# Three gated linear-recurrence branches, output projection, residual and RMS norm

A Trainium2 kernel in Tile, and a series of changes to it. Each change is traced through the code, then its result is given.

The kernel splits inputs and weights into `F32R` high and low parts and forms each input projection on PE as three accumulated matmuls over eight K blocks. DVE and ACT evacuate the sums into operands for four hg heads, four gla heads in two pairs, and two mLSTM pairs. `Weave` runs one `projections` generator and many chains against a modelled clock, and the order in which it steps them is the order in which PE gets its instructions. Each PSUM pool has two slots, mirrored for `ptree`, `ptr` and `po` by the tags `"pt"`, `"tp"` and `"po"`, while lists such as `outs`, `trees` and `states_done` hold chains back until earlier work has been issued. Ten of the twelve branch outputs go through `ydram`, two stay in SBUF, and a last loop projects them, adds `x` and normalises.

## The kernel

This version passes the check below.

~~~python
from contextlib import ExitStack
import concourse.bass as bass
import concourse.tile as tile
from concourse import mybir
from concourse._compat import with_exitstack
F32 = mybir.dt.float32
F32R = mybir.dt.float32r
U8 = mybir.dt.uint8
AF = mybir.ActivationFunctionType
OP = mybir.AluOpType
PS = bass.MemoryType.PSUM
T = 1024
D = 1024
C = 128
NC = T // C
KC = D // 128
EPS = 1e-6
LEVELS = (1, 2, 4, 8, 16, 32, 64)
def piece_columns():
    p = []
    for h in range(4):
        p.append((f"f{h}", "nt", 512 + 128 * h))
        p.append((f"q{h}", "nt", 128 * h))
        p.append((f"z{h}", "nt", 1536 + 128 * h))
    for r in range(2):
        p.append((f"v{r}", "tn", 1024 + 256 * r))
        p.append((f"gq{r}", "nt", 2048 + 128 * r))
        p.append((f"gk{r}", "nt", 2304 + 128 * r))
        p.append((f"gv{r}", "tn", 2560 + 256 * r))
        p.append((f"mq{r}", "nt", 3600 + 128 * r))
        p.append((f"mk{r}", "nt", 3856 + 128 * r))
        p.append((f"mv{r}", "tn", 4112 + 256 * r))
        p.append((f"mo{r}", "tn", 4632 + 256 * r))
    for h in range(4):
        p.append((f"gz{h}", "nt", 3088 + 128 * h))
        p.append((f"mz{h}", "nt", 5144 + 128 * h))
    return p
PIECES = piece_columns()
WIDX, BIDX, VIDX = {}, {}, {}
NW = 0
for _n, _k, _c in PIECES:
    if _n == "v0":
        WIDX[_n] = None
    else:
        WIDX[_n] = NW
        NW += 1 if _k == "nt" else 2
    if _k == "nt":
        BIDX[_n] = len(BIDX)
    else:
        VIDX[_n] = len(VIDX)
NB = len(BIDX)
NV = len(VIDX)
ODD = 24
WIDE = 256 + ODD
KSPLIT = ((0, 3), (3, 6), (6, 8))
PC_NW, PC_B = 0, KC
PC_LB = PC_B + NB
PC_BA = PC_LB + 4
PC_CW = PC_BA + 2
PC_CB = PC_CW + 16
PC_YW = PC_CB + 4
NPC = PC_YW + 12
LAG = 1.5
HELD = 1e9
class Weave:
    def __init__(self, tags):
        self.now, self.chains = 0.0, []
        self.slots = {t: [0.0] * n for t, n in tags.items()}
    def start(self, chain, after=0.0):
        self.chains.append([self.now + after, None, chain])
    def ready(self, want):
        return want is None or (min(self.slots[want]) <= self.now if isinstance(want, str) else want())
    def run(self, work):
        need = None
        while work is not None or self.chains:
            c = next((c for c in self.chains if c[0] <= self.now and self.ready(c[1])), None)
            if c is not None:
                if isinstance(c[1], str):
                    s = self.slots[c[1]]
                    s[s.index(min(s))] = HELD
                c[1] = None
                r = next(c[2], False)
                if r is False:
                    self.chains.remove(c)
                elif not isinstance(r, tuple):
                    c[1] = r
                else:
                    self.now += r[0]
                    c[0] = self.now + r[1]
                    if len(r) > 2:
                        s = self.slots[r[2]]
                        s[s.index(HELD)] = self.now + r[3]
            elif work is not None and self.ready(need):
                r = next(work, False)
                need = None
                if r is False:
                    work = None
                elif callable(r):
                    need = r
                else:
                    self.now += r
            else:
                times = [c[0] for c in self.chains] + [min(s) for s in self.slots.values()]
                self.now = min(t for t in times if self.now < t < HELD)
@with_exitstack
def kernel_body(ctx: ExitStack, tc: tile.TileContext, x, xt, wt, wide, cols, vbias, wa2, wout, fw, masks, sel,
                      ident_in, out):
    nc = tc.nc
    const = ctx.enter_context(tc.tile_pool(name="const", bufs=1))
    big = ctx.enter_context(tc.tile_pool(name="big", bufs=5))
    fp = ctx.enter_context(tc.tile_pool(name="fp", bufs=3))
    wk = ctx.enter_context(tc.tile_pool(name="wk", bufs=2))
    ht = ctx.enter_context(tc.tile_pool(name="ht", bufs=16))
    wp = ctx.enter_context(tc.tile_pool(name="wp", bufs=2))
    pmain = ctx.enter_context(tc.tile_pool(name="pmain", bufs=2, space=PS))
    ptree = ctx.enter_context(tc.tile_pool(name="ptree", bufs=2, space=PS))
    ptr = ctx.enter_context(tc.tile_pool(name="ptr", bufs=2, space=PS))
    po = ctx.enter_context(tc.tile_pool(name="po", bufs=2, space=PS))
    pc = const.tile([128, NPC], F32, name="pc")
    ident = const.tile([128, 128], F32, name="ident")
    mk = const.tile([128, 5, 64], U8, name="mk")
    dc = const.tile([128, 2, NC, 32], F32, name="dc")
    sl = const.tile([128, 512], F32R, name="sl")
    wa = const.tile([128, 256], F32R, name="wa")
    RX = const.tile([128, T], F32R, name="RX")
    RSB = const.tile([128, T], F32, name="RSB")
    rs = const.tile([128, NC], F32, name="rs")
    att = const.tile([128, 2, NC, C], F32, name="att")
    neg = const.tile([128, C], F32, name="neg")
    lb = const.tile([128, 12], F32, name="lb")
    mhalf = const.tile([128, 8], F32, name="mhalf")
    nc.vector.memset(mhalf, -0.5)
    def load_consts():
        mf = fp.tile([128, 80], F32, name="f")
        nc.sync.dma_start(mf, masks)
        nc.vector.tensor_copy(mk.rearrange("p l (c x) -> p l c x", x=16),
                              mf.rearrange("p (l x) -> p l x", x=16)[:, :, None].to_broadcast([128, 5, 4, 16]))
        nc.gpsimd.memset(dc, 0.0)
        st = fp.tile([128, 512], F32, name="f")
        nc.sync.dma_start(st, sel)
        nc.vector.tensor_copy(sl, st)
        st = fp.tile([128, 256], F32, name="f")
        nc.sync.dma_start(st, wa2)
        nc.vector.memset(wa.bitcast(F32), 0.0)
        nc.vector.tensor_copy(wa[0:96], st[0:96])
        nc.vector.tensor_sub(wa[64:96], st[64:96], wa[64:96].bitcast(F32))
        nc.gpsimd.memset(RX.bitcast(F32), 0.0)
        nc.gpsimd.memset(att, 0.0)
        nc.gpsimd.memset(neg, 0.0)
        nc.gpsimd.affine_select(neg, neg, pattern=[[1, C]], compare_op=OP.is_ge, fill=-1e30, base=0, channel_multiplier=-1)
    bq = const.tile([128, 2], F32, name="bq")
    def lower_bound():
        l0 = pc[:, PC_LB:PC_LB + 4]
        nc.vector.tensor_sub(lb[:, 0:4], l0, l0)
        nc.scalar.activation(lb[:, 4:8], lb[:, 0:4], AF.Exp)
        nc.vector.reciprocal(lb[:, 8:12], lb[:, 4:8])
        nc.vector.tensor_mul(lb[:, 4:8], lb[:, 4:8], lb[:, 8:12])
        nc.vector.tensor_sub(lb[:, 0:4], lb[:, 4:8], lb[:, 4:8])
        nc.vector.tensor_scalar(lb[:, 4:8], lb[:, 0:4], -1.0, 1.0, op0=OP.mult, op1=OP.add)
        for r in range(2):
            nc.vector.tensor_scalar(bq[:, r:r + 1], bcol(f"gq{r}"), 0.125, None, op0=OP.mult)
    def bcol(name):
        return pc[:, PC_B + BIDX[name]:PC_B + BIDX[name] + 1]
    def rstd_of(ss, n, dst):
        nc.gpsimd.tensor_scalar(dst, ss, 1.0 / n, EPS, op0=OP.mult, op1=OP.add)
        nc.gpsimd.tensor_tensor(dst, dst, mhalf[:, 0:dst.shape[1]], op=OP.pow)
    def load_w(src, parts=1, steps=None):
        raw = wp.tile([128, 1024], F32, name="wraw", bufs=2)
        hi = wp.tile([128, 1024], F32R, name="whi", bufs=3)
        lo = wp.tile([128, 1024], F32R, name="wlo", bufs=3)
        n = src.shape[1] // parts
        def part(i):
            s = slice(i * n, i * n + n)
            nc.sync.dma_start(raw[:, s], src[:, s])
            nc.scalar.activation(hi[:, s], raw[:, s], AF.Copy)
            nc.vector.tensor_sub(lo[:, s], raw[:, s], hi[:, s].bitcast(F32))
        for i in range(parts):
            if steps is None:
                part(i)
            else:
                steps.append(lambda i=i: part(i))
        return hi, lo
    HI = [ht.tile([128, T], F32R, name="hT") for _ in range(KC)]
    LO = [ht.tile([128, T], F32R, name="hT") for _ in range(KC)]
    def build_h(k, parts=1, steps=None):
        xr = fp.tile([128, T], F32, name="f")
        w = pc[:, PC_NW + k:PC_NW + k + 1]
        n = T // parts
        def part(i):
            s = slice(i * n, i * n + n)
            nc.sync.dma_start(xr[:, s], xt[k][:, s])
            nc.scalar.activation(HI[k][:, s], xr[:, s], AF.Copy, scale=w)
            nc.vector.scalar_tensor_tensor(LO[k][:, s], xr[:, s], w, HI[k][:, s].bitcast(F32), op0=OP.mult, op1=OP.subtract)
        for i in range(parts):
            if steps is None:
                part(i)
            else:
                steps.append(lambda i=i: part(i))
    ss = const.tile([128, NC], F32, name="ss")
    def row_scale(half):
        for i in range(4 * half, 4 * half + 4):
            xr = fp.tile([128, D], F32, name="f")
            nc.sync.dma_start(xr, x[i * 128:(i + 1) * 128, :])
            nc.scalar.activation(xr, xr, AF.Square, accum_out=ss[:, i:i + 1])
        hs = slice(4 * half, 4 * half + 4)
        rstd_of(ss[:, hs], D, rs[:, hs])
        p = ptr.tile([128, 512], F32, name="tp")
        for j in range(4):
            nc.tensor.transpose(p[:, j * 128:(j + 1) * 128], rs[:, 4 * half + j:4 * half + j + 1].to_broadcast([128, 128]), ident)
        nc.scalar.activation(RSB[:, 512 * half:512 * half + 512], p, AF.Copy)
    def proj_first(pieces):
        first = []
        ws = [load_w(wt[WIDX[pieces[0][0]]], 2, first)]
        build_h(0, 2, first)
        for i in (0, 2, 3, 1):
            first[i]()
        ps = [[pl.tile([128, 512], F32, name=nm) for _ in range(2)] for pl, nm in ((pmain, "pm"), (po, "po"), (ptree, "pt"))]
        done = [0, 0, 0]
        for k in range(KC):
            if k:
                build_h(k)
            if 0 < k < 3:
                ws.append(load_w(wt[WIDX[pieces[k][0]]]))
            if k == KC - 1:
                row_scale(0)
                row_scale(1)
            for i, (hi, lo) in enumerate(ws):
                for kk in range(done[i], k + 1):
                    ks = slice(128 * kk, 128 * kk + 128)
                    for half in range(2):
                        s = slice(512 * half, 512 * half + 512)
                        nc.tensor.matmul(ps[i][half], hi[:, ks], HI[kk][:, s], start=kk == 0, stop=False)
                        nc.tensor.matmul(ps[i][half], hi[:, ks], LO[kk][:, s], start=False, stop=False)
                        nc.tensor.matmul(ps[i][half], lo[:, ks], HI[kk][:, s], start=False, stop=kk == KC - 1)
                done[i] = k + 1
        for (_, dst, evac), pp in zip(pieces, ps):
            for half in range(2):
                nc.vector.tensor_mul(dst(half), pp[half], RSB[:, 512 * half:512 * half + 512])
                evac(half)
    def nt_half(hi, lo, s):
        p = pmain.tile([128, 512], F32, name="pm")
        for k in range(KC):
            ks = slice(128 * k, 128 * k + 128)
            nc.tensor.matmul(p, hi[:, ks], HI[k][:, s], start=k == 0, stop=False)
            nc.tensor.matmul(p, hi[:, ks], LO[k][:, s], start=False, stop=False)
            nc.tensor.matmul(p, lo[:, ks], HI[k][:, s], start=False, stop=k == KC - 1)
            yield 0.65
        return p
    def proj_nt(name, dst, evac):
        hi, lo = load_w(wt[WIDX[name]])
        for half in range(2):
            s = slice(512 * half, 512 * half + 512)
            p = yield from nt_half(hi, lo, s)
            nc.vector.tensor_mul(dst(half), p, RSB[:, s])
            evac(half)
    def proj_tn(name, evac):
        n, w = WIDE if name == "v0" else 256, []
        vb = wk.tile([128, WIDE], F32, name="vb", bufs=1)
        v = vbias[VIDX[name]]
        nc.sync.dma_start(vb[:, :n], bass.AP(tensor=v.tensor, offset=v.offset, ap=[[0, 128], [1, n]]))
        if name == "v0":
            for k0, k1 in KSPLIT:
                t = load_w(wide[:, k0 * WIDE:k1 * WIDE])
                w += [(t, k - k0) for k in range(k0, k1)]
        else:
            for a in range(2):
                t = load_w(wt[WIDX[name] + a])
                w += [(t, k) for k in range(4)]
        for c in range(NC):
            p = pmain.tile([128, 512], F32, name="pm")[:, :n]
            ts = slice(c * 128, (c + 1) * 128)
            for k in range(KC):
                (hi, lo), kk = w[k]
                ks = slice(n * kk, n * kk + n)
                nc.tensor.matmul(p, HI[k][:, ts], hi[:, ks], start=k == 0, stop=False)
                nc.tensor.matmul(p, HI[k][:, ts], lo[:, ks], start=False, stop=False)
                nc.tensor.matmul(p, LO[k][:, ts], hi[:, ks], start=False, stop=k == KC - 1)
                yield 0.32
            evac(c, p, vb)
    def scaled(dst, p, c, b):
        nc.vector.scalar_tensor_tensor(dst, p, rs[:, c:c + 1], b, op0=OP.mult, op1=OP.add)
    def proj_v(name, odd=None):
        V = big.tile([128, NC, 2, 130], F32, name="big")
        hv = lambda a: a.rearrange("p (h v) -> p h v", h=2)
        def ev(c, p, vb):
            scaled(V[:, c, :, 0:128], hv(p[:, 0:256]), c, hv(vb[:, 0:256]))
            if odd is not None:
                scaled(odd[:, c, :], p[:, 256:], c, vb[:, 256:])
        yield from proj_tn(name, ev)
        return V
    def z_piece(name):
        z = wk.tile([128, 1 + T], F32, name="zg")
        zs = lambda half: z[:, 1 + 512 * half:513 + 512 * half]
        def evac(half):
            nc.scalar.activation(zs(half), zs(half), AF.Silu, bias=bcol(name))
            if half:
                nc.gpsimd.tensor_copy(z[:, 0:1], z[:, T:T + 1])
        return z, (name, zs, evac)
    def proj_z(name):
        z, piece = z_piece(name)
        yield from proj_nt(*piece)
        return z
    def tree(Q, K, F, A, dA, nh, half, done):
        hs = slice(4 * half, 4 * half + 4)
        s = slice(512 * half, 512 * half + 512)
        Qc = Q[:, :, s].rearrange("p h (c t) -> p h c t", c=4)
        Kc = K.rearrange("p (c t) -> p c t", c=NC)[:, hs]
        def quads(rhs, n):
            p = ptree.tile([128, 512], F32, name="pt")
            pv = p[:, 0:nh * 4 * n].rearrange("p (h c x) -> p h c x", h=nh, c=4)
            for c in range(4):
                for a in range(0, 128, 32):
                    nc.tensor.matmul(pv[a:a + 32, :, c, :], Kc[:, c, a:a + 32], rhs(c, a), start=True, stop=True)
            return p[:, 0:nh * 4 * n].rearrange("p (h x) -> p h x", h=nh)
        cost = 0.5 + 0.2 * (nh - 1)
        lag = 0.9 + 0.5 * (nh - 1)
        for li, g in enumerate(LEVELS):
            nb = 512 // (2 * g)
            bq = 32 // (2 * g)
            Qr = Q[:, :, s].rearrange("p h (n two g) -> p h n two g", two=2, g=g)
            Kr = K[:, s].rearrange("p (n two g) -> p n two g", two=2, g=g)
            Fr = F[:, s].rearrange("p (n two g) -> p n two g", two=2, g=g)
            tl = Fr[:, :, 0, g - 1:g]
            tr = Fr[:, :, 1, g - 1:g]
            yield "pt"
            if g <= 16:
                p = quads(lambda c, a: Qr[:, :, c * 4 * bq + a // 32 * bq:c * 4 * bq + (a // 32 + 1) * bq, 1, :], 16)
                dr = dA[:, :, hs, :].rearrange("p h c (n two g) -> p h (c n) two g", two=2, g=g)
                nc.vector.copy_predicated(dr[:, :, :, 1, :],
                                          mk[:, li, :].rearrange("p (n g) -> p n g", g=g)[:, None]
                                          .to_broadcast([128, nh, 64 // g, g]),
                                          p.rearrange("p h (n g) -> p h n g", g=g))
            else:
                p = ptree.tile([128, 512], F32, name="pt")
                pv = p[:, 0:nh * 4 * g].rearrange("p (h c x) -> p h c x", h=nh, c=4)
                for c in range(4):
                    for a in range(0, 128, 2 * g):
                        nc.tensor.matmul(pv[a:a + g, :, c, :], Kc[:, c, a:a + g], Qc[:, :, c, a + g:a + 2 * g],
                                         start=True, stop=True)
                for a in range(0, 128, 2 * g):
                    nc.scalar.activation(A[a:a + g, :, hs, a + g:a + 2 * g], pv[a:a + g], AF.Copy)
            tlb = tl[:, None].to_broadcast([128, nh, nb, g]) if nh > 1 else tl.to_broadcast([128, nb, g])
            qd = Qr[:, :, :, 1, :] if nh > 1 else Qr[:, 0, :, 1, :]
            nc.vector.tensor_tensor(qd, qd, tlb, op=OP.mult)
            nc.vector.tensor_tensor(Kr[:, :, 0, :], Kr[:, :, 0, :], tr.to_broadcast([128, nb, g]), op=OP.mult)
            nc.vector.tensor_tensor(tr, tr, tl, op=OP.mult)
            if g == 16:
                for a in range(0, 128, 32):
                    nc.scalar.activation(A[a:a + 32, :, hs, a:a + 32], dA[a:a + 32, :, hs], AF.Copy)
            yield cost, lag + 0.2 + LAG, "pt", 1.0
        done.append(half)
    yend = const.tile([128, 8], F32, name="yend")
    ydram = tc.dram_tile([10, 128, T], F32, name="ydram")
    def finish_half(o, osb, z, yi, half, first, cost):
        p = yield from norm_transposed(o, osb, cost, "po", 3.0)
        yield lambda: not half or yi in first
        y = wk.tile([128, 513], F32, name="y")
        nc.vector.scalar_tensor_tensor(y[:, 0:512], p, pc[:, PC_YW + yi:PC_YW + yi + 1], z[:, 512 * half:512 * half + 512],
                                       op0=OP.mult, op1=OP.mult)
        if half:
            nc.gpsimd.tensor_copy(y[:, 512:513], yend[:, yi:yi + 1])
            nc.sync.dma_start(ydram[yi, :, 511:T], y)
        else:
            first.append(yi)
            nc.gpsimd.tensor_copy(yend[:, yi:yi + 1], y[:, 0:1])
            nc.sync.dma_start(ydram[yi, :, 0:511], y[:, 1:512])
        yield 0.44, 0.0, "tp", 1.2
    def norm_transposed(o, osb, *held):
        st = wk.tile([128, 8], F32, name="st", bufs=4)
        sq = wk.tile([128, 128], F32, name="sq")
        for j in range(4):
            nc.scalar.activation(sq, o[:, j, :], AF.Square, accum_out=st[:, j:j + 1])
        rstd_of(st[:, 0:4], 128, st[:, 4:8])
        for j in range(4):
            nc.scalar.activation(osb[:, j, :], o[:, j, :], AF.Copy, scale=st[:, 4 + j:5 + j])
        yield (held[0], 5.0) + held[1:] if held else (0.0, 5.0)
        yield "tp"
        p = ptr.tile([128, 512], F32, name="tp")
        for j in range(4):
            nc.tensor.transpose(p[:, j * 128:(j + 1) * 128], osb[:, j, :], ident)
        return p
    def k_transposed(Kc, half, scale=None):
        kd = wk.tile([128, 4, 128], F32, name="kd")
        p = ptr.tile([128, 512], F32, name="tp")
        for j in range(4):
            nc.tensor.transpose(p[:, j * 128:(j + 1) * 128], Kc[:, 4 * half + j, :], ident)
        if scale is None:
            nc.scalar.activation(kd.rearrange("p c d -> p (c d)"), p, AF.Copy)
        else:
            nc.vector.tensor_tensor(kd.rearrange("p c (h d) -> p c h d", h=2),
                                    p.rearrange("p (c h d) -> p c h d", c=4, h=2),
                                    scale(half), op=OP.mult)
        return kd
    def states(Kc, V, F, heads, S, half):
        yield "tp"
        kd = k_transposed(Kc, half)
        yield 0.44, 2.0, "tp", 1.5
        yield "pt"
        p = ptree.tile([128, 4, 128], F32, name="pt")
        for j in range(4):
            c = 4 * half + j
            for h, (r0, r1) in heads:
                nc.tensor.matmul(p[r0:r1, j, :], kd[:, j, r0:r1], V[:, c, h, 0:128], start=True, stop=True)
        for j in range(4):
            c = 4 * half + j
            if c == 0:
                nc.scalar.activation(S[:, 0, 0:128], p[:, 0, :], AF.Copy)
            else:
                nc.vector.scalar_tensor_tensor(S[:, c, 0:128], S[:, c - 1, 0:128], F[:, c * 128 + 127:c * 128 + 128],
                                               p[:, j, :], op0=OP.mult, op1=OP.add)
        yield 0.21 * 4 * len(heads), 0.0, "pt", 1.6
    def att_out(h, a, Q, V, S, z, yi, half, states_done, first, out_done):
        yield "po"
        o = po.tile([128, 4, 128], F32, name="po")
        for j in range(4):
            c = 4 * half + j
            nc.tensor.matmul(o[:, j, :], a[:, c, :], V[:, c, h, 0:128], start=True, stop=c == 0)
            if c:
                nc.tensor.matmul(o[:, j, :], Q[:, c * 128:(c + 1) * 128], S[:, c - 1, 0:128], start=False, stop=True)
        osb = wk.tile([128, 4, 128], F32, name="osb")
        if not half:
            yield 1.7, 0.0
            yield lambda: len(states_done) > 1
            nc.tensor.matmul(o[0:1, 0, :], Q[:, T:T + 1], S[:, NC - 1, 0:128], start=True, stop=True)
        yield from finish_half(o, osb, z, yi, half, first, 0.2 if not half else 1.7)
        out_done.append((yi, half))
    def tail(w, heads, rows, Q, K, F, V, zs, yi, trees, ready, out_done):
        yield lambda: ready() and 0 in trees
        S = wk.tile([128, NC, 130], F32, name="S", bufs=1)
        Kc = K.rearrange("p (c t) -> p c t", c=NC)
        states_done, first = [], []
        for half in range(2):
            yield lambda: half in trees
            yield from states(Kc, V[0], F, list(zip(heads, rows)), S, half)
            yield 0.0, 2.5
            states_done.append(half)
            for i, h in enumerate(heads):
                yield lambda: len(zs) > i
                w.start(att_out(h, att[:, (yi + i) % 2], Q[:, i], V[0], S, zs[i], yi + i, half, states_done, first, out_done))
    mcol = const.tile([128, 3, 4, NC], F32, name="mcol")
    scr_a = tc.dram_tile([2, 128, 128], F32R, name="scr_a")
    scr_g = tc.dram_tile([4, 32, 128], F32R, name="scr_g")
    def gate_rows(od):
        G = big.tile([128, 16, 128], F32, name="big")
        oi, oa, R3 = G[:, 0], G[:, 1], G[:, 2]
        mr = G[0:1, 3]
        iR, fR, t, B, m, r1, e1 = (G[0:32, 4 + k] for k in range(7))
        mpc = G[0:32, 11, 0:1]
        ah = G[:, 12:14].bitcast(F32R)
        gh = G[:, 12:16].bitcast(F32R)
        nc.gpsimd.tensor_copy(oi[:, 0:64].rearrange("p (k h c) -> p c k h", k=2, c=NC),
                              od[:, :, 0:8].rearrange("p c (k h) -> p c k h", k=2))
        nc.gpsimd.tensor_copy(oa.rearrange("p (a c) -> p c a", c=NC), od[:, :, 8:24])
        yield 0.0, 2.0
        yield "tp"
        p = ptr.tile([128, 512], F32, name="tp")
        nc.tensor.transpose(p[0:64, 0:128], oi[:, 0:64], ident)
        nc.tensor.transpose(p[:, 128:256], oa, ident)
        nc.vector.tensor_copy(iR, p[0:32, 0:128])
        nc.vector.tensor_copy(fR, p[32:64, 0:128])
        nc.vector.tensor_copy(ah[:, 0], p[:, 128:256])
        nc.vector.tensor_sub(ah[:, 1], p[:, 128:256], ah[:, 0].bitcast(F32))
        nc.gpsimd.dma_start(scr_a.rearrange("s p t -> p s t"), ah)
        for row, part in ((8, 0), (40, 1), (72, 0)):
            nc.gpsimd.dma_start(RX[row:row + 16], scr_a[part].rearrange("(a c) t -> a (c t)", c=NC))
        nc.scalar.activation(t, fR, AF.Abs)
        nc.scalar.activation(t, t, AF.Exp, scale=-1.0)
        nc.scalar.activation(t, t, AF.Ln, bias=1.0)
        nc.vector.scalar_tensor_tensor(fR, fR, 0.0, t, op0=OP.min, op1=OP.subtract)
        nc.vector.tensor_tensor_scan(B, fR, fR, 0.0, op0=OP.add, op1=OP.bypass)
        nc.vector.tensor_tensor_scan(m, fR, iR, -1e30, op0=OP.add, op1=OP.max)
        yield 0.3, 9.0, "tp", 1.8
        yield "tp"
        p = ptr.tile([128, 512], F32, name="tp")
        nc.tensor.transpose(p[0:1, 0:32], B[:, C - 1:C], ident[0:32, 0:32])
        nc.tensor.transpose(p[0:1, 32:64], m[:, C - 1:C], ident[0:32, 0:32])
        nc.vector.memset(mr[:, 64:128], 0.0)
        nc.vector.tensor_copy(mr[:, 0:64], p[0:1, 0:64])
        for h in range(4):
            c0 = NC * h
            nc.vector.tensor_tensor_scan(mr[:, 64 + c0:64 + c0 + NC], mr[:, c0:c0 + NC], mr[:, 32 + c0:32 + c0 + NC], 0.0,
                                         op0=OP.add, op1=OP.max)
        hc = lambda a: a.rearrange("p (h c) -> p h c", c=NC)
        nc.vector.tensor_copy(hc(mr[:, 96:128])[:, :, 1:NC], hc(mr[:, 64:96])[:, :, 0:NC - 1])
        yield 0.3, 3.0, "tp", 1.0
        yield "tp"
        p = ptr.tile([128, 512], F32, name="tp")
        nc.tensor.transpose(p[0:32, 64:65], mr[:, 96:128], ident[0:1, 0:1])
        nc.vector.tensor_copy(mpc, p[0:32, 64:65])
        nc.vector.scalar_tensor_tensor(m, B, mpc, m, op0=OP.add, op1=OP.max)
        nc.vector.tensor_sub(R3[0:32], iR, B)
        nc.vector.tensor_sub(r1, B, m)
        nc.vector.tensor_scalar(e1, r1, mpc, None, op0=OP.add)
        nc.vector.tensor_scalar(R3[32:64], R3[0:32], r1[:, C - 1:C], None, op0=OP.add)
        nc.vector.tensor_scalar(R3[64:96], m, -1.0, None, op0=OP.mult)
        for k, src in ((0, r1), (2, e1)):
            nc.vector.tensor_copy(gh[0:32, k], src)
            nc.vector.tensor_sub(gh[0:32, k + 1], src, gh[0:32, k].bitcast(F32))
        nc.gpsimd.dma_start(scr_g.rearrange("s p t -> p s t"), gh[0:32])
        for k in range(4):
            nc.gpsimd.dma_start(RX[32 * k:32 * k + 4], scr_g[k].rearrange("(h c) t -> h (c t)", c=NC))
        yield 0.1, 3.0, "tp", 1.0
        yield "tp"
        p = ptr.tile([128, 512], F32, name="tp")
        nc.tensor.transpose(p[:, 128:224], R3[0:96], ident[0:96, 0:96])
        mc = mcol.rearrange("p k h c -> p (k h c)")
        nc.vector.tensor_copy(mc[:, 0:32], p[:, 128:160])
        nc.scalar.activation(mc[:, 32:96], p[:, 160:224], AF.Exp)
        yield 0.2, 4.0, "tp", 2.5
    def gla_alpha(r, als):
        al = fp.tile([128, T], F32, name="al", bufs=2)
        b = pc[:, PC_BA + r:PC_BA + r + 1]
        def logits(half):
            p = po.tile([128, 512], F32, name="po")
            nc.tensor.matmul(p, wa[0:96, 128 * r:128 * r + 128], RX[0:96, 512 * half:512 * half + 512], start=True, stop=True)
            return p
        for half in range(2):
            yield "po"
            nc.scalar.activation(al[:, 512 * half:512 * half + 512], logits(half), AF.Abs, bias=b)
            yield 0.22, 0.0, "po", 1.5
        nc.scalar.activation(al, al, AF.Exp, scale=-1.0)
        nc.scalar.activation(al, al, AF.Ln, bias=1.0)
        yield 0.0, 5.5
        for half in range(2):
            yield "po"
            s = slice(512 * half, 512 * half + 512)
            p = logits(half)
            nc.vector.tensor_scalar(p, p, b, 0.0, op0=OP.add, op1=OP.min)
            nc.vector.tensor_sub(al[:, s], p, al[:, s])
            yield 0.22, 0.0, "po", 2.0
        nc.scalar.activation(al, al, AF.Exp, scale=1.0 / 16.0)
        als.append(al)
    def ml_weights(r, E):
        for h in range(2):
            hh = 2 * r + h
            for half in range(2):
                s = slice(512 * half, 512 * half + 512)
                yield "pt"
                p = ptree.tile([128, 512], F32, name="pt")
                nc.tensor.matmul(p, sl[0:64, 128 * hh:128 * hh + 128], RX[0:64, s], start=True, stop=True)
                nc.vector.tensor_tensor(att[:, h, 4 * half:4 * half + 4, :], p.rearrange("p (c t) -> p c t", c=4),
                                        neg[:, None, :].to_broadcast([128, 4, 128]), op=OP.add)
                for j in range(4):
                    c = 4 * half + j
                    nc.scalar.activation(att[:, h, c, :], att[:, h, c, :], AF.Exp, bias=mcol[:, 0, hh, c:c + 1])
                yield 0.22, 0.0, "pt", 2.0
        for half in range(2):
            s = slice(512 * half, 512 * half + 512)
            yield "pt"
            p = ptree.tile([128, 512], F32, name="pt")
            nc.tensor.matmul(p, sl[64:128, 128 * r:128 * r + 128], RX[64:128, s], start=True, stop=True)
            nc.scalar.activation(E[:, s], p, AF.Exp)
            yield 0.22, 0.0, "pt", 1.5
    def conv(P, q, dst):
        w = lambda j: pc[:, PC_CW + 4 * q + j:PC_CW + 4 * q + j + 1]
        nc.vector.tensor_scalar(dst, P[:, 0:T], w(0), pc[:, PC_CB + q:PC_CB + q + 1], op0=OP.mult, op1=OP.add)
        for j in range(1, 4):
            nc.vector.scalar_tensor_tensor(dst, P[:, j:j + T], w(j), dst, op0=OP.mult, op1=OP.add)
        nc.scalar.activation(dst, dst, AF.Silu)
    def proj_conv(name):
        P = fp.tile([128, T + 3], F32, name="f")
        nc.vector.memset(P[:, 0:3], 0.0)
        ps = lambda half: P[:, 3 + 512 * half:515 + 512 * half]
        yield from proj_nt(name, ps, lambda half: nc.scalar.activation(ps(half), ps(half), AF.Identity, bias=bcol(name)))
        return P
    def ml_att(r, Q, K, E):
        Kc = K.rearrange("p (c t) -> p c t", c=NC)
        Qc = Q.rearrange("p h (c t) -> p h c t", c=NC)
        for c0 in range(0, NC, 2):
            yield "pt"
            p = ptree.tile([128, 2, 2, 128], F32, name="pt")
            for c in range(c0, c0 + 2):
                nc.tensor.matmul(p[:, :, c - c0, :], Kc[:, c, :], Qc[:, :, c, :], start=True, stop=True)
            nc.vector.tensor_mul(att[:, :, c0:c0 + 2, :], att[:, :, c0:c0 + 2, :], p)
            yield 0.86, 0.0, "pt", 1.3
        for h in range(2):
            hs = slice(64 * h, 64 * h + 64)
            nc.vector.tensor_mul(Q[hs, h, :], Q[hs, h, :], E[hs, :])
    def ml_states(r, K, E, V, S, half):
        Kc = K.rearrange("p (c t) -> p c t", c=NC)
        yield "tp"
        kd = k_transposed(Kc, half, lambda hf: mcol[:, 1, 2 * r:2 * r + 2, 4 * hf:4 * hf + 4]
                          .rearrange("p h c -> p c h")[:, :, :, None]
                          .to_broadcast([128, 4, 2, 64]))
        yield 0.44, 1.2, "tp", 1.2
        for j0 in range(0, 4 - half, 2):
            nj = min(2, 4 - half - j0)
            yield "pt"
            p = ptree.tile([128, 2, 130], F32, name="pt")
            for j in range(nj):
                c = 4 * half + j0 + j
                for h in range(2):
                    hs = slice(64 * h, 64 * h + 64)
                    nc.tensor.matmul(p[hs, j, 0:129], kd[:, j0 + j, hs], V[:, c, h, 0:129], start=True, stop=True)
            for j in range(nj):
                c = 4 * half + j0 + j
                if c == 0:
                    nc.scalar.activation(S[:, 1, 0:129], p[:, 0, 0:129], AF.Copy)
                else:
                    nc.vector.scalar_tensor_tensor(S[:, c + 1, 0:129], S[:, c, 0:129], E[:, c * 128 + 127:c * 128 + 128],
                                                   p[:, j, 0:129], op0=OP.mult, op1=OP.add)
            yield 0.22 * nj, 0.0, "pt", 1.2
    def ml_out(r, Q, S, V, og, ys, half, gates):
        hb = [wk.tile([128, 4, 128], F32, name="osb") for _ in range(2)]
        for j in range(4):
            c = 4 * half + j
            yield lambda: len(gates) > c
            yield "po"
            o = po.tile([128, 2, 130], F32, name="po")
            for h in range(2):
                nc.tensor.matmul(o[:, h, 0:129], att[:, h, c, :], V[:, c, h, 0:129], start=True, stop=c == 0)
                if c:
                    nc.tensor.matmul(o[:, h, 0:129], Q[:, h, c * 128:(c + 1) * 128], S[:, c, 0:129], start=False, stop=True)
            d = wk.tile([128, 2], F32, name="dn", bufs=4)
            nc.scalar.activation(d, o[:, :, 128], AF.Abs)
            nc.vector.tensor_tensor(d, d, mcol[:, 2, 2 * r:2 * r + 2, c], op=OP.max)
            nc.vector.reciprocal(d, d)
            for h in range(2):
                nc.vector.scalar_tensor_tensor(hb[h][:, j, :], o[:, h, 0:128], d[:, h:h + 1], og[:, c, h, 0:128],
                                               op0=OP.mult, op1=OP.mult)
            yield 0.86, 0.0, "po", 2.5
        yield 0.0, 1.5
        for h in range(2):
            p = yield from norm_transposed(hb[h], hb[h])
            yi = 8 + 2 * r + h
            nc.scalar.activation(ys[h][:, 512 * half:512 * half + 512], p, AF.Copy, scale=pc[:, PC_YW + yi:PC_YW + yi + 1])
            yield 0.44, 0.0, "tp", 1.2
    def ml_chain(w, r, ready, PQK, Vs, ogs, gates, ys, zs, done):
        yield ready
        Q = big.tile([128, 2, T], F32, name="big")
        nc.gpsimd.memset(Q[0:64, 1, :], 0.0)
        nc.gpsimd.memset(Q[64:128, 0, :], 0.0)
        tq = fp.tile([128, T], F32, name="al", bufs=2)
        conv(PQK[0], r, tq)
        for h in range(2):
            hs = slice(64 * h, 64 * h + 64)
            nc.vector.tensor_scalar(Q[hs, h, :], tq[hs], 0.125, None, op0=OP.mult)
        K = fp.tile([128, T], F32, name="f")
        conv(PQK[1], 2 + r, K)
        E = fp.tile([128, T], F32, name="al", bufs=2)
        yield from ml_weights(r, E)
        yield 0.0, 8.0
        yield from ml_att(r, Q, K, E)
        yield lambda: len(Vs) > 0
        V = Vs[0]
        S = wk.tile([128, NC, 130], F32, name="S", bufs=1)
        yield from ml_states(r, K, E, V, S, 0)
        yield from ml_states(r, K, E, V, S, 1)
        ys += [fp.tile([128, T], F32, name="f") for _ in range(2)]
        yield from ml_out(r, Q, S, V, ogs[0], ys, 0, gates)
        yield from ml_out(r, Q, S, V, ogs[0], ys, 1, gates)
        for h in range(2):
            yield lambda: len(zs) > h
            for half in range(2):
                s = slice(512 * half, 512 * half + 512)
                nc.vector.tensor_mul(ys[h][:, s], ys[h][:, s], zs[h][:, 1 + 512 * half:513 + 512 * half])
                if r == 0:
                    nc.sync.dma_start(ydram[8 + h, :, s], ys[h][:, s])
        done.append(r)
    def hg_qkf(h):
        F = fp.tile([128, T], F32, name="f")
        QK = big.tile([128, 2, 1040], F32, name="big")
        fs = lambda half: F[:, 512 * half:512 * half + 512]
        qs = lambda half: QK[:, 0, 1 + 512 * half:513 + 512 * half]
        def evf(half):
            nc.scalar.activation(fs(half), fs(half), AF.Sigmoid, bias=bcol(f"f{h}"))
            nc.vector.tensor_scalar(fs(half), fs(half), lb[:, 4 + h:5 + h], lb[:, h:h + 1], op0=OP.mult, op1=OP.add)
            nc.vector.tensor_scalar(QK[:, 1, 512 * half:512 * half + 512], fs(half), -1.0, 1.0, op0=OP.mult, op1=OP.add)
        return QK, F, [(f"f{h}", fs, evf),
                       (f"q{h}", qs, lambda half: nc.scalar.activation(qs(half), qs(half), AF.Silu, bias=bcol(f"q{h}")))]
    def gla_qk(r):
        Q = big.tile([128, 2, 1040], F32, name="big")
        K = fp.tile([128, T], F32, name="f")
        nc.gpsimd.memset(Q[0:64, 1, :], 0.0)
        nc.gpsimd.memset(Q[64:128, 0, :], 0.0)
        hi, lo = load_w(wt[WIDX[f"gq{r}"]])
        for half in range(2):
            s = slice(512 * half, 512 * half + 512)
            p = yield from nt_half(hi, lo, s)
            for h in range(2):
                hs = slice(64 * h, 64 * h + 64)
                q = Q[hs, h, 1 + 512 * half:513 + 512 * half]
                nc.vector.tensor_mul(q, p[hs], RSB[hs, s])
                nc.scalar.activation(q, q, AF.Identity, bias=bq[hs, r:r + 1], scale=0.125)
        ks = lambda half: K[:, 512 * half:512 * half + 512]
        yield from proj_nt(f"gk{r}", ks, lambda half: nc.scalar.activation(ks(half), ks(half), AF.Identity, bias=bcol(f"gk{r}")))
        return Q, K
    nc.sync.dma_start(pc, cols)
    QK, F, pieces = hg_qkf(0)
    z, zp = z_piece("z0")
    nc.sync.dma_start(ident, ident_in)
    lower_bound()
    proj_first(pieces + [zp])
    load_consts()
    w = Weave({"pt": 2, "tp": 2, "po": 2})
    outs, als, gated, last = [], [], [], []
    LAST = []
    def hg_trees(h, QK, F):
        done = []
        for half in range(2):
            def chain(half=half):
                yield lambda: len(outs) >= 2 * (h - 1)
                yield from tree(QK[:, 0:1], QK[:, 1, 0:T], F, att[:, h % 2:h % 2 + 1], dc[:, h % 2:h % 2 + 1], 1, half, done)
            w.start(chain(), 2.5 + 0.5 * half)
        return done
    def gates(od):
        yield from gate_rows(od)
        yield 0.0, 4.0
        for r in range(2):
            yield from gla_alpha(r, als)
    def projections():
        od = wk.tile([128, NC, ODD], F32, name="od", bufs=1)
        q, f, zs = QK, F, [z]
        trees = hg_trees(0, q, f)
        for h in range(4):
            if h:
                yield lambda: len(outs) >= 2 * (h - 2)
                q, f, pieces = hg_qkf(h)
                for pce in pieces:
                    yield from proj_nt(*pce)
                trees, zs = hg_trees(h, q, f), []
            vs = [V] if h % 2 else []
            w.start(tail(w, [h % 2], [(0, 128)], q[:, 0:1], q[:, 1, 0:T], f, vs, zs, h, trees,
                         lambda h=h, vs=vs: len(outs) >= 2 * h and len(vs) > 0, outs))
            if h % 2 == 0:
                V = yield from proj_v(f"v{h // 2}", None if h else od)
                vs.append(V)
                if h == 0:
                    w.start(gates(od))
            if h:
                yield lambda: len(outs) >= 2 * (h - 1)
                zs.append((yield from proj_z(f"z{h}")))
        for r in range(2):
            Q, K = yield from gla_qk(r)
            trees, vs, zs = [], [], []
            for half in range(2):
                def chain(r=r, Q=Q, K=K, half=half, trees=trees):
                    yield lambda: len(outs) >= 8 + 4 * r and len(als) > r
                    yield from tree(Q, K, als[r], att, dc, 2, half, trees)
                w.start(chain(), 2.5 + 0.5 * half)
            w.start(gla_tail(r, Q, K, vs, zs, trees))
            vs.append((yield from proj_v(f"gv{r}")))
            for a in range(2):
                yield lambda: len(outs) >= 8 + 4 * (r - 1) + 4
                zs.append((yield from proj_z(f"gz{2 * r + a}")))
        for r in range(2):
            PQK, Vs, ogs, gts, ys, zs = [], [], [], [], [], []
            for nm in "qk":
                PQK.append((yield from proj_conv(f"m{nm}{r}")))
            w.start(ml_chain(w, r, lambda r=r: len(outs) >= 16 and len(last) >= r, PQK, Vs, ogs, gts, ys, zs, last), 1.5)
            V = yield from proj_v(f"mv{r}")
            nc.vector.memset(V[:, :, :, 128:129], 1.0)
            Vs.append(V)
            og = big.tile([128, NC, 2, 128], F32, name="big")
            ogs.append(og)
            def evo(c, p, vb):
                o = og[:, c].rearrange("p h v -> p (h v)")
                scaled(o, p, c, vb[:, 0:256])
                nc.scalar.activation(o, o, AF.Sigmoid)
                gts.append(c)
            yield from proj_tn(f"mo{r}", evo)
            for a in range(2):
                zs.append((yield from proj_z(f"mz{2 * r + a}")))
        LAST.extend(ys)
    def gla_tail(r, Q, K, vs, zs, trees):
        yield lambda: len(trees) > 0
        yield from tail(w, [0, 1], [(0, 64), (64, 128)], Q, K, als[r], vs, zs, 4 + 2 * r, trees,
                        lambda: len(outs) >= 8 + 4 * r and len(vs) > 0, outs)
    with tc.manual_schedule(engines={mybir.EngineType.PE}):
        w.run(projections())
    ys = LAST
    fwb = fp.tile([128, D], F32, name="al", bufs=2)
    nc.sync.dma_start(fwb, bass.AP(tensor=fw.tensor, offset=fw.offset, ap=[[0, 128], [1, D]]))
    WO, raws = [], []
    for k in range(12):
        if k < 3:
            WO.append(load_w(wout[k * 128:(k + 1) * 128, :]))
            continue
        if k in (3, 5):
            raws = big.tile([128, 2, 1024], F32, name="big")
            raws = [raws[:, 0], raws[:, 1]]
        elif k in (7, 8):
            raws = [wp.tile([128, 1024], F32, name="wraw", bufs=2)]
        elif k == 9:
            raws = [att[:, j].rearrange("p c t -> p (c t)") for j in range(2)]
        elif k == 11:
            raws = [wk.tile([128, 1024], F32, name="S", bufs=1)]
        raw = raws.pop(0)
        nc.sync.dma_start(raw, wout[k * 128:(k + 1) * 128, :])
        if k < 11:
            hi, lo = ht.tile([128, 1024], F32R, name="hT"), ht.tile([128, 1024], F32R, name="hT")
        else:
            hi, lo = fp.tile([128, 1024], F32R, name="al", bufs=2), fp.tile([128, 1024], F32R, name="f")
        nc.scalar.activation(hi, raw, AF.Copy)
        nc.vector.tensor_sub(lo, raw, hi.bitcast(F32))
        WO.append((hi, lo))
    for i in range(NC):
        ts = slice(i * 128, (i + 1) * 128)
        yr = big.tile([128, 10, 128], F32, name="big")
        yh = big.tile([128, 12, 128], F32R, name="big")
        yl = big.tile([128, 12, 128], F32R, name="big")
        nc.sync.dma_start(yr, ydram[:, :, ts].rearrange("k p t -> p k t"))
        nc.scalar.activation(yh[:, 0:10], yr, AF.Copy)
        nc.vector.tensor_sub(yl[:, 0:10], yr, yh[:, 0:10].bitcast(F32))
        for h in range(2):
            nc.scalar.activation(yh[:, 10 + h], ys[h][:, ts], AF.Copy)
            nc.vector.tensor_sub(yl[:, 10 + h], ys[h][:, ts], yh[:, 10 + h].bitcast(F32))
        xr = wk.tile([128, D], F32, name="zg")
        nc.sync.dma_start(xr, x[ts, :])
        st = wk.tile([128, 8], F32, name="st", bufs=4)
        for half in range(2):
            ns = slice(512 * half, 512 * half + 512)
            p = pmain.tile([128, 512], F32, name="pm")
            for k in range(12):
                hi, lo = WO[k]
                nc.tensor.matmul(p, yh[:, k], hi[:, ns], start=k == 0, stop=False)
                nc.tensor.matmul(p, yh[:, k], lo[:, ns], start=False, stop=False)
                nc.tensor.matmul(p, yl[:, k], hi[:, ns], start=False, stop=k == 11)
            nc.vector.tensor_add(xr[:, ns], p, xr[:, ns])
            sq = wk.tile([128, 512], F32, name="y")
            nc.scalar.activation(sq, xr[:, ns], AF.Square, accum_out=st[:, half:half + 1])
        nc.gpsimd.tensor_add(st[:, 2:3], st[:, 0:1], st[:, 1:2])
        rstd_of(st[:, 2:3], D, st[:, 3:4])
        nc.vector.scalar_tensor_tensor(xr, xr, st[:, 3:4], fwb, op0=OP.mult, op1=OP.mult)
        nc.sync.dma_start(out[ts, :], xr)
def _layout(inputs):
    import numpy as np
    f = lambda n: np.asarray(inputs[n])
    w_in, b_in = f("w_in")[0], f("b_in")[0]
    wt = np.zeros((NW, 128, 1024), w_in.dtype)
    cols = np.zeros((128, NPC), w_in.dtype)
    vb = np.zeros((NV, WIDE), w_in.dtype)
    def kmajor(w):
        return w.reshape(w.shape[0] // 128, 128, w.shape[1]).transpose(1, 0, 2).reshape(128, -1)
    wide = np.concatenate([w_in[:, 1024:1280], w_in[:, 4624:4632], w_in[:, 3072:3088]], axis=1)
    vb[0, 256:] = np.concatenate([b_in[4624:4632], b_in[3072:3088]])
    for name, kind, c in PIECES:
        i = WIDX[name]
        if kind == "nt":
            wt[i] = kmajor(w_in[:, c:c + 128])
            cols[:, PC_B + BIDX[name]] = b_in[c:c + 128]
            continue
        vb[VIDX[name], :256] = b_in[c:c + 256]
        for a in range(2):
            if i is not None:
                wt[i + a] = kmajor(w_in[512 * a:512 * a + 512, c:c + 256])
    cols[:, PC_NW:PC_NW + KC] = f("norm_w")[0].reshape(KC, 128).T
    cols[:, PC_LB:PC_LB + 4] = f("hg_lb_logits")[0].reshape(4, 128).T
    cols[:, PC_BA:PC_BA + 2] = f("gla_b_a2")[0].reshape(2, 128).T
    cw = f("ml_conv_w")[0].reshape(4, 4, 128)
    for q in range(4):
        cols[:, PC_CW + 4 * q:PC_CW + 4 * q + 4] = cw[:, q, :].T
    cols[:, PC_CB:PC_CB + 4] = f("ml_conv_b")[0].reshape(4, 128).T
    for b, n in enumerate(("hg_norm_w", "gla_norm_w", "ml_norm_w")):
        cols[:, PC_YW + 4 * b:PC_YW + 4 * b + 4] = f(n)[0].reshape(4, 128).T
    wa2 = np.zeros((128, 256), w_in.dtype)
    for r0 in (8, 40, 72):
        wa2[r0:r0 + 16] = f("gla_w_a2")[0]
    masks = np.zeros((128, 80), np.float32)
    s = np.arange(128)[:, None] % 32
    xx = np.arange(16)[None, :]
    for li, g in enumerate(LEVELS[:5]):
        masks[:, 16 * li:16 * li + 16] = s // g == 2 * (xx // g)
    sel = np.zeros((128, 512), np.float32)
    for part in (0, 32):
        for h in range(4):
            sel[part + h, 128 * h:128 * h + 128] = 1
        for r in range(2):
            for h in range(2):
                sel[64 + part + 2 * r + h, 128 * r + 64 * h:128 * r + 64 * h + 64] = 1
    xt = np.ascontiguousarray(f("x")[0].T).reshape(KC, 128, T)
    return {"x": f("x")[0], "xt": xt, "wt": wt, "wide": kmajor(wide), "cols": cols, "vbias": vb, "wa2": wa2, "wout": f("w_out")[0],
            "fw": f("final_norm_w"), "masks": masks, "sel": sel, "ident": np.eye(128, dtype=np.float32)}
def kernel(**inputs):
    import numpy as _np
    import concourse.bacc as _bacc
    import concourse.tile as _tile
    from concourse import mybir as _mybir
    from concourse.bass_utils import run_bass_kernel_spmd as _run
    nc = _bacc.Bacc("TRN2", target_bir_lowering=False, num_devices=1)
    arrays, args = {}, []
    for name, a in _layout(inputs).items():
        a = _np.ascontiguousarray(a)
        arrays[f"in_{name}_dram"] = a
        args.append(nc.dram_tensor(f"in_{name}_dram", a.shape, _mybir.dt.from_np(a.dtype), kind="ExternalInput").ap())
    args.append(nc.dram_tensor("out_0_dram", (T, D), _mybir.dt.float32, kind="ExternalOutput").ap())
    with _tile.TileContext(nc, schedule_with_timeline_sim=True) as tc:
        kernel_body(tc, *args)
    r = _run(nc, [arrays], core_ids=[0])
    return r.results[0]["out_0_dram"].reshape(1, T, D)
~~~

## The check

Each version is built for the chip and then run in the instruction-level simulator with its race detector on. The run must end, and the outputs must be finite and agree with the reference within bounds. A version can fail by a data race (a PSUM bank conflict among them), a semaphore race, a deadlock, NaN or inf, wrong values, a read of memory that it has not written, or a refusal by the build. The simulator fills memory that was never written with NaN and refuses most reads of bytes that still belong to an earlier tile. Tile gives a tile its slot at its first write; tiles of one tag take their slots in the order in which the code first writes them, while other ready work may be reordered; a deadlock over slots is found when the kernel is built.

## Change 1, to the kernel above

~~~diff
--- before.py
+++ after.py
@@ -432,7 +432,7 @@
         for half in range(2):
             yield lambda: half in trees
             yield from states(Kc, V[0], F, list(zip(heads, rows)), S, half)
-            yield 0.0, 2.5
+            yield 0.0, 1.3
             states_done.append(half)
             for i, h in enumerate(heads):
                 yield lambda: len(zs) > i
@@ -543,7 +543,7 @@
                 for j in range(4):
                     c = 4 * half + j
                     nc.scalar.activation(att[:, h, c, :], att[:, h, c, :], AF.Exp, bias=mcol[:, 0, hh, c:c + 1])
-                yield 0.22, 0.0, "pt", 2.0
+                yield 0.22, 0.0, "pt", 1.2
         for half in range(2):
             s = slice(512 * half, 512 * half + 512)
             yield "pt"
~~~

The change shortens two modelled delays in `Weave`'s timing, the pause after `states` in `tail` from 2.5 to 1.3 and the `"pt"` hold in `ml_weights` from 2.0 to 1.2. Two things are to be checked: whether every `ptree` tile's first matmul waits only on readers that need no later PE instruction, and whether `att_out` reads `S` only after `states` has written it.

`tree`, `states`, `ml_weights`, `ml_att` and `ml_states` are the chains that ask for `"pt"`. After `yield "pt"` each creates its `ptree` tile, issues its matmuls and issues every DVE or ACT reader before the next yield, which returns the slot. No other chain runs in between, and `proj_first` evacuates its two tiles before `Weave` starts. When a new tile's first matmul is issued, the readers of all earlier `ptree` tiles are already issued, their operands come from earlier code, and the `S` and `E` slots that some of them fill were freed by chains that the `outs` and `last` guards have seen finish. The hold of `1.2` only changes `self.slots`: a shorter hold makes PE wait, but for nothing that PE has yet to issue.

`states` writes `S[:, 0]` to `S[:, 3]` for half 0 and `S[:, 4]` to `S[:, 7]` for half 1. `tail` reaches `yield 0.0, 1.3` after `states` has returned, and only then appends to `states_done` and starts `att_out`. That chain reads indices 0 to 2 or 3 to 6; the late matmul reads `S[:, NC - 1]`, index 7, behind `len(states_done) > 1`. Every read follows its write in the code, so the tracked dependency makes PE wait whatever the pause.

Verdict: it passes the check.

Result: the version passed the check.

## Change 2, on top of change 1

~~~diff
--- before.py
+++ after.py
@@ -60,8 +60,7 @@
 PC_CB = PC_CW + 16
 PC_YW = PC_CB + 4
 NPC = PC_YW + 12
-LAG = 1.5
-HELD = 1e9
+LAG = 0.5
 class Weave:
     def __init__(self, tags):
         self.now, self.chains = 0.0, []
@@ -75,11 +74,8 @@
         while work is not None or self.chains:
             c = next((c for c in self.chains if c[0] <= self.now and self.ready(c[1])), None)
             if c is not None:
-                if isinstance(c[1], str):
-                    s = self.slots[c[1]]
-                    s[s.index(min(s))] = HELD
+                r = next(c[2], False)
                 c[1] = None
-                r = next(c[2], False)
                 if r is False:
                     self.chains.remove(c)
                 elif not isinstance(r, tuple):
@@ -89,7 +85,7 @@
                     c[0] = self.now + r[1]
                     if len(r) > 2:
                         s = self.slots[r[2]]
-                        s[s.index(HELD)] = self.now + r[3]
+                        s[s.index(min(s))] = self.now + r[3]
             elif work is not None and self.ready(need):
                 r = next(work, False)
                 need = None
@@ -101,7 +97,7 @@
                     self.now += r
             else:
                 times = [c[0] for c in self.chains] + [min(s) for s in self.slots.values()]
-                self.now = min(t for t in times if self.now < t < HELD)
+                self.now = min(t for t in times if t > self.now)
 @with_exitstack
 def kernel_body(ctx: ExitStack, tc: tile.TileContext, x, xt, wt, wide, cols, vbias, wa2, wout, fw, masks, sel,
                       ident_in, out):
@@ -349,23 +345,21 @@
                     nc.scalar.activation(A[a:a + 32, :, hs, a:a + 32], dA[a:a + 32, :, hs], AF.Copy)
             yield cost, lag + 0.2 + LAG, "pt", 1.0
         done.append(half)
-    yend = const.tile([128, 8], F32, name="yend")
     ydram = tc.dram_tile([10, 128, T], F32, name="ydram")
-    def finish_half(o, osb, z, yi, half, first, cost):
-        p = yield from norm_transposed(o, osb, cost, "po", 3.0)
+    def finish_half(o, osb, z, yi, half, first):
+        p = yield from norm_transposed(o, osb)
         yield lambda: not half or yi in first
         y = wk.tile([128, 513], F32, name="y")
         nc.vector.scalar_tensor_tensor(y[:, 0:512], p, pc[:, PC_YW + yi:PC_YW + yi + 1], z[:, 512 * half:512 * half + 512],
                                        op0=OP.mult, op1=OP.mult)
         if half:
-            nc.gpsimd.tensor_copy(y[:, 512:513], yend[:, yi:yi + 1])
+            nc.gpsimd.tensor_copy(y[:, 512:513], first[yi][:, 0:1])
             nc.sync.dma_start(ydram[yi, :, 511:T], y)
         else:
-            first.append(yi)
-            nc.gpsimd.tensor_copy(yend[:, yi:yi + 1], y[:, 0:1])
+            first[yi] = y
             nc.sync.dma_start(ydram[yi, :, 0:511], y[:, 1:512])
         yield 0.44, 0.0, "tp", 1.2
-    def norm_transposed(o, osb, *held):
+    def norm_transposed(o, osb):
         st = wk.tile([128, 8], F32, name="st", bufs=4)
         sq = wk.tile([128, 128], F32, name="sq")
         for j in range(4):
@@ -373,7 +367,7 @@
         rstd_of(st[:, 0:4], 128, st[:, 4:8])
         for j in range(4):
             nc.scalar.activation(osb[:, j, :], o[:, j, :], AF.Copy, scale=st[:, 4 + j:5 + j])
-        yield (held[0], 5.0) + held[1:] if held else (0.0, 5.0)
+        yield 0.0, 2.6
         yield "tp"
         p = ptr.tile([128, 512], F32, name="tp")
         for j in range(4):
@@ -394,7 +388,7 @@
     def states(Kc, V, F, heads, S, half):
         yield "tp"
         kd = k_transposed(Kc, half)
-        yield 0.44, 2.0, "tp", 1.5
+        yield 0.44, 1.0, "tp", 0.9
         yield "pt"
         p = ptree.tile([128, 4, 128], F32, name="pt")
         for j in range(4):
@@ -418,17 +412,20 @@
             if c:
                 nc.tensor.matmul(o[:, j, :], Q[:, c * 128:(c + 1) * 128], S[:, c - 1, 0:128], start=False, stop=True)
         osb = wk.tile([128, 4, 128], F32, name="osb")
-        if not half:
-            yield 1.7, 0.0
+        if half:
+            yield 1.7, 0.0, "po", 2.6
+        else:
+            yield 1.7, 0.0, "po", 4.0
             yield lambda: len(states_done) > 1
-            nc.tensor.matmul(o[0:1, 0, :], Q[:, T:T + 1], S[:, NC - 1, 0:128], start=True, stop=True)
-        yield from finish_half(o, osb, z, yi, half, first, 0.2 if not half else 1.7)
+            nc.tensor.matmul(o[0:1, 0, :], Q[:, T:T + 1], S[:, NC - 1, 0:128], start=False, stop=True)
+            yield 0.2, 0.0
+        yield from finish_half(o, osb, z, yi, half, first)
         out_done.append((yi, half))
     def tail(w, heads, rows, Q, K, F, V, zs, yi, trees, ready, out_done):
         yield lambda: ready() and 0 in trees
         S = wk.tile([128, NC, 130], F32, name="S", bufs=1)
         Kc = K.rearrange("p (c t) -> p c t", c=NC)
-        states_done, first = [], []
+        states_done, first = [], {}
         for half in range(2):
             yield lambda: half in trees
             yield from states(Kc, V[0], F, list(zip(heads, rows)), S, half)
@@ -701,7 +698,7 @@
             def chain(half=half):
                 yield lambda: len(outs) >= 2 * (h - 1)
                 yield from tree(QK[:, 0:1], QK[:, 1, 0:T], F, att[:, h % 2:h % 2 + 1], dc[:, h % 2:h % 2 + 1], 1, half, done)
-            w.start(chain(), 2.5 + 0.5 * half)
+            w.start(chain(), 1.5 + 0.5 * half)
         return done
     def gates(od):
         yield from gate_rows(od)
@@ -737,7 +734,7 @@
                 def chain(r=r, Q=Q, K=K, half=half, trees=trees):
                     yield lambda: len(outs) >= 8 + 4 * r and len(als) > r
                     yield from tree(Q, K, als[r], att, dc, 2, half, trees)
-                w.start(chain(), 2.5 + 0.5 * half)
+                w.start(chain(), 1.5 + 0.5 * half)
             w.start(gla_tail(r, Q, K, vs, zs, trees))
             vs.append((yield from proj_v(f"gv{r}")))
             for a in range(2):
~~~

The change removes `HELD` reservations, shortens several delays, frees `"po"` before the last matmul into `o`, gives that matmul `start=False`, and keeps `y` in `first` instead of copying to `yend`. Two things are to be checked: whether two `y` slots suffice for all `y` tiles live across both halves and heads, and whether no later `po` tile needs `o`'s slot before that matmul.

`y` has two slots in `wk`. A half-0 tile now stays live as `first[yi]` until half 1 runs `nc.gpsimd.tensor_copy(y[:, 512:513], first[yi][:, 0:1])`. An hg `tail` has one head, so two slots serve it. The first gla `tail` has heads 0 and 1, `yi` 4 and 5. Its half-0 chains start before `states` of half 1, and `Weave.run` takes the first ready entry of `self.chains`, so the `y` tiles are written as (4, half 0), (5, half 0), (4, half 1), (5, half 1).

The first two fill both slots. The copy into (4, half 1) needs a slot; (4, half 0) leaves only after that copy has read it, and (5, half 0) only after the copy into (5, half 1), first written after (4, half 1). The circle closes.

Half-1 chains start once `states_done` has two entries, behind the late matmuls in the list, so they cannot take `o`'s slot early. By the page "PSUM — Partial Sum Buffer" of the Trainium skill, the `start=True` matmuls of the next three chunks have cleared the written bits of the whole bank, so on the chip the late matmul's `start=False` still overwrites its row. The slot deadlock stops instruction ordering before a complete program exists.

Verdict: it deadlocks.

Result: the version deadlocked.

~~~text
DeadlockException: Deadlock detected!
Tile y_3882 (needed by I-3884, InstTensorCopy from kernel.py::356) is waiting for a slot of tag 'y' (without tag= or offset=, a tile's tag is its name) of pool 'wk' (bufs=2); all of that tag's slots are held by y_3848, y_3856.
Tile tp_4483 (needed by I-4484, InstMatmult from kernel.py::380) is waiting for a slot of tag 'tp' (without tag= or offset=, a tile's tag is its name) of pool 'ptr' (bufs=2); all of that tag's slots are held by tp_3877, tp_3892.
Tile vb_5187 (needed by I-5188, InstDMACopy from kernel.py::256) is waiting for a slot of tag 'vb' (without tag= or offset=, a tile's tag is its name) of pool 'wk' (bufs=1); all of that tag's slots are held by vb_4893.
[cut]
~~~

## Change 3, on top of change 1

~~~diff
--- before.py
+++ after.py
@@ -89,7 +89,7 @@
                     c[0] = self.now + r[1]
                     if len(r) > 2:
                         s = self.slots[r[2]]
-                        s[s.index(HELD)] = self.now + r[3]
+                        s[s.index(min(s))] = self.now + r[3]
             elif work is not None and self.ready(need):
                 r = next(work, False)
                 need = None
@@ -101,7 +101,7 @@
                     self.now += r
             else:
                 times = [c[0] for c in self.chains] + [min(s) for s in self.slots.values()]
-                self.now = min(t for t in times if self.now < t < HELD)
+                self.now = min(t for t in times if t > self.now)
 @with_exitstack
 def kernel_body(ctx: ExitStack, tc: tile.TileContext, x, xt, wt, wide, cols, vbias, wa2, wout, fw, masks, sel,
                       ident_in, out):
@@ -349,23 +349,21 @@
                     nc.scalar.activation(A[a:a + 32, :, hs, a:a + 32], dA[a:a + 32, :, hs], AF.Copy)
             yield cost, lag + 0.2 + LAG, "pt", 1.0
         done.append(half)
-    yend = const.tile([128, 8], F32, name="yend")
     ydram = tc.dram_tile([10, 128, T], F32, name="ydram")
-    def finish_half(o, osb, z, yi, half, first, cost):
-        p = yield from norm_transposed(o, osb, cost, "po", 3.0)
+    def finish_half(o, osb, z, yi, half, first):
+        p = yield from norm_transposed(o, osb)
         yield lambda: not half or yi in first
         y = wk.tile([128, 513], F32, name="y")
         nc.vector.scalar_tensor_tensor(y[:, 0:512], p, pc[:, PC_YW + yi:PC_YW + yi + 1], z[:, 512 * half:512 * half + 512],
                                        op0=OP.mult, op1=OP.mult)
         if half:
-            nc.gpsimd.tensor_copy(y[:, 512:513], yend[:, yi:yi + 1])
+            nc.gpsimd.tensor_copy(y[:, 512:513], first[yi][:, 0:1])
             nc.sync.dma_start(ydram[yi, :, 511:T], y)
         else:
-            first.append(yi)
-            nc.gpsimd.tensor_copy(yend[:, yi:yi + 1], y[:, 0:1])
+            first[yi] = y
             nc.sync.dma_start(ydram[yi, :, 0:511], y[:, 1:512])
         yield 0.44, 0.0, "tp", 1.2
-    def norm_transposed(o, osb, *held):
+    def norm_transposed(o, osb):
         st = wk.tile([128, 8], F32, name="st", bufs=4)
         sq = wk.tile([128, 128], F32, name="sq")
         for j in range(4):
@@ -373,7 +371,7 @@
         rstd_of(st[:, 0:4], 128, st[:, 4:8])
         for j in range(4):
             nc.scalar.activation(osb[:, j, :], o[:, j, :], AF.Copy, scale=st[:, 4 + j:5 + j])
-        yield (held[0], 5.0) + held[1:] if held else (0.0, 5.0)
+        yield 0.0, 2.6
         yield "tp"
         p = ptr.tile([128, 512], F32, name="tp")
         for j in range(4):
@@ -394,7 +392,7 @@
     def states(Kc, V, F, heads, S, half):
         yield "tp"
         kd = k_transposed(Kc, half)
-        yield 0.44, 2.0, "tp", 1.5
+        yield 0.44, 1.0, "tp", 0.9
         yield "pt"
         p = ptree.tile([128, 4, 128], F32, name="pt")
         for j in range(4):
@@ -418,17 +416,20 @@
             if c:
                 nc.tensor.matmul(o[:, j, :], Q[:, c * 128:(c + 1) * 128], S[:, c - 1, 0:128], start=False, stop=True)
         osb = wk.tile([128, 4, 128], F32, name="osb")
-        if not half:
-            yield 1.7, 0.0
+        if half:
+            yield 1.7, 0.0, "po", 2.6
+        else:
+            yield 1.7, 0.0, "po", 4.0
             yield lambda: len(states_done) > 1
-            nc.tensor.matmul(o[0:1, 0, :], Q[:, T:T + 1], S[:, NC - 1, 0:128], start=True, stop=True)
-        yield from finish_half(o, osb, z, yi, half, first, 0.2 if not half else 1.7)
+            nc.tensor.matmul(o[0:1, 0, :], Q[:, T:T + 1], S[:, NC - 1, 0:128], start=False, stop=True)
+            yield 0.2, 0.0
+        yield from finish_half(o, osb, z, yi, half, first)
         out_done.append((yi, half))
     def tail(w, heads, rows, Q, K, F, V, zs, yi, trees, ready, out_done):
         yield lambda: ready() and 0 in trees
         S = wk.tile([128, NC, 130], F32, name="S", bufs=1)
         Kc = K.rearrange("p (c t) -> p c t", c=NC)
-        states_done, first = [], []
+        states_done, first = [], {}
         for half in range(2):
             yield lambda: half in trees
             yield from states(Kc, V[0], F, list(zip(heads, rows)), S, half)
@@ -701,7 +702,7 @@
             def chain(half=half):
                 yield lambda: len(outs) >= 2 * (h - 1)
                 yield from tree(QK[:, 0:1], QK[:, 1, 0:T], F, att[:, h % 2:h % 2 + 1], dc[:, h % 2:h % 2 + 1], 1, half, done)
-            w.start(chain(), 2.5 + 0.5 * half)
+            w.start(chain(), 1.5 + 0.5 * half)
         return done
     def gates(od):
         yield from gate_rows(od)
@@ -737,7 +738,7 @@
                 def chain(r=r, Q=Q, K=K, half=half, trees=trees):
                     yield lambda: len(outs) >= 8 + 4 * r and len(als) > r
                     yield from tree(Q, K, als[r], att, dc, 2, half, trees)
-                w.start(chain(), 2.5 + 0.5 * half)
+                w.start(chain(), 1.5 + 0.5 * half)
             w.start(gla_tail(r, Q, K, vs, zs, trees))
             vs.append((yield from proj_v(f"gv{r}")))
             for a in range(2):
~~~

The change keeps the `HELD` marking but releases the minimum slot, frees `"po"` earlier, gives the last matmul into `o` `start=False`, replaces `yend` by `y` tiles kept in `first`, and shortens delays. Two things are to be checked: whether each `first[yi]` can be read and released before its `y` slot is needed, and whether `Weave.slots` still admits only PE orders that the PSUM slots allow.

`first[yi] = y` keeps a half-0 tile in use until half 1 of that `yi` copies `first[yi][:, 0:1]` into its own `y[:, 512:513]`. The tag has `bufs=2`. In the gla `tail` for `r` = 0 two heads run, `yi` 4 and 5. Both half-0 chains stand ahead of both half-1 chains in `self.chains` and reach `yield "tp"` earlier, so both half-0 tiles are written first and take both slots.

Half 1 of `yi` 4 then needs a third slot for its `y`. Slot one is released by the copy that writes this very tile; slot two by the copy into half 1 of `yi` 5, whose tile must follow it. Neither can go. Both half-1 `p` tiles keep the two `ptr` slots, and PE stops at a later `k_transposed`.

For PSUM, `yield 1.7, 0.0, "po", 4.0` hands a `"po"` entry back before the late matmul into `o`; within a `tail`, half-1 chains still start only after `states_done` has two entries. On the chip the late `start=False` still overwrites its row, because the `start=True` matmuls of chunks 1 to 3 have cleared the bank's written bits. The slot deadlock comes while instructions are being ordered.

Verdict: it deadlocks.

Result: the version deadlocked.

~~~text
DeadlockException: Deadlock detected!
Tile y_3876 (needed by I-3878, InstTensorCopy from kernel.py::360) is waiting for a slot of tag 'y' (without tag= or offset=, a tile's tag is its name) of pool 'wk' (bufs=2); all of that tag's slots are held by y_3844, y_3858.
Tile tp_4483 (needed by I-4484, InstMatmult from kernel.py::384) is waiting for a slot of tag 'tp' (without tag= or offset=, a tile's tag is its name) of pool 'ptr' (bufs=2); all of that tag's slots are held by tp_3871, tp_3912.
Tile vb_5181 (needed by I-5182, InstDMACopy from kernel.py::260) is waiting for a slot of tag 'vb' (without tag= or offset=, a tile's tag is its name) of pool 'wk' (bufs=1); all of that tag's slots are held by vb_4893.
[cut]
~~~

## Change 4, to the kernel above

~~~diff
--- before.py
+++ after.py
@@ -89,7 +89,7 @@
                     c[0] = self.now + r[1]
                     if len(r) > 2:
                         s = self.slots[r[2]]
-                        s[s.index(HELD)] = self.now + r[3]
+                        s[s.index(min(s))] = self.now + r[3]
             elif work is not None and self.ready(need):
                 r = next(work, False)
                 need = None
@@ -101,7 +101,7 @@
                     self.now += r
             else:
                 times = [c[0] for c in self.chains] + [min(s) for s in self.slots.values()]
-                self.now = min(t for t in times if self.now < t < HELD)
+                self.now = min(t for t in times if t > self.now)
 @with_exitstack
 def kernel_body(ctx: ExitStack, tc: tile.TileContext, x, xt, wt, wide, cols, vbias, wa2, wout, fw, masks, sel,
                       ident_in, out):
~~~

The change makes `Weave.run` release the slot with the smallest time instead of one marked `HELD`, and lets the clock advance to any later time, `HELD` included. Two things are to be checked: whether `slots` never admits a chain whose PSUM tile must wait on later PE work, and whether every waiting chain can still proceed without `self.now` reaching `HELD`.

Each tag has two entries and its pool two slots. A request turns a finite entry into `HELD`; a release overwrites `min(s)`, so it clears a `HELD` only when both entries are `HELD`. From none, the reachable pairs of `HELD` entries and holding chains are (1, 1), (1, 0), (2, 1) and (2, 2). Holders never exceed `HELD` entries, and a request needs a finite entry, so at most one other chain holds a tile. Chains release after issuing their tile's last access. Half-1 copies of `o` may wait for `osb`, but the half-0 transposes that free it ask only for `"tp"`, and the chains of any later `tail` or `ml_chain` ask for `"po"` only once `outs` shows those halves done.

`times` yields `HELD` only if nothing finite lies ahead. Two `HELD` entries imply a holder. A `"pt"` holder releases before another chain runs. A `"tp"` holder pauses only at `not half or yi in first`, already true because half 0 stands earlier in `self.chains` and asks first. A `"po"` holder pauses at `len(states_done) > 1`, which `tail` satisfies through `zs`, `trees`, `"tp"` and `"pt"`; none of these then needs a `"po"` slot, and the `outs` guards ahead of that `z` are already met when `tail` starts. Every holder thus releases at a finite time, and the clock stays below `HELD`.

Verdict: it passes the check.

Result: the version passed the check.

## Change 5, on top of change 1

~~~diff
--- before.py
+++ after.py
@@ -432,7 +432,7 @@
         for half in range(2):
             yield lambda: half in trees
             yield from states(Kc, V[0], F, list(zip(heads, rows)), S, half)
-            yield 0.0, 1.3
+            yield 0.0, 2.5
             states_done.append(half)
             for i, h in enumerate(heads):
                 yield lambda: len(zs) > i
@@ -701,7 +701,7 @@
             def chain(half=half):
                 yield lambda: len(outs) >= 2 * (h - 1)
                 yield from tree(QK[:, 0:1], QK[:, 1, 0:T], F, att[:, h % 2:h % 2 + 1], dc[:, h % 2:h % 2 + 1], 1, half, done)
-            w.start(chain(), 2.5 + 0.5 * half)
+            w.start(chain(), 1.5 + 0.5 * half)
         return done
     def gates(od):
         yield from gate_rows(od)
@@ -737,7 +737,7 @@
                 def chain(r=r, Q=Q, K=K, half=half, trees=trees):
                     yield lambda: len(outs) >= 8 + 4 * r and len(als) > r
                     yield from tree(Q, K, als[r], att, dc, 2, half, trees)
-                w.start(chain(), 2.5 + 0.5 * half)
+                w.start(chain(), 1.5 + 0.5 * half)
             w.start(gla_tail(r, Q, K, vs, zs, trees))
             vs.append((yield from proj_v(f"gv{r}")))
             for a in range(2):
~~~

The change restores the pause after `states` in `tail` to 2.5 and starts the `tree` chains of `hg_trees` and the `gla_qk` loop one unit earlier. Two things are to be checked: whether everything the first `quads` matmuls wait for completes without a later PE instruction, and whether the `outs` guards order `tree`'s writes of `att` and `dc` after all earlier reads.

The first `quads` matmuls read `K` and `Q` and write a `ptree` tile. For head 0 `proj_first` has issued every evacuation before `hg_trees(0, q, f)`; for heads 1 to 3 the loop over `proj_nt` ends before `hg_trees(h, q, f)`; `gla_qk` returns before its chains start. So the matmuls and the DVE and ACT writes behind `Q` and `K` precede them in the code. Every `"pt"` chain issues its tile's readers before yielding again. The delay `1.5 + 0.5 * half` sets only `c[0]`; an early PE instruction waits for work already issued.

Head `h` writes `att[:, h % 2]` and `dc[:, h % 2]`, last used by head `h - 2`. Each head adds two entries to `outs`, and `tail` admits head `h` at `2 * h`, so entries come in head order. `len(outs) >= 2 * (h - 1)` means heads up to `h - 2` have issued their `att_out` matmuls and, earlier, the copies from `dc`. The gla chains write both indices behind `8 + 4 * r`: eight hg entries, plus four for the first pair. The guards are independent of the delay, so each write is ordered after those reads.

Verdict: it passes the check.

Result: the version passed the check.
